# A change to a kernel

A Trainium2 kernel in raw Bass. Each change is traced through the code before it is run; then its result is given, and at the end why.

## The inputs

From the reference program:

~~~python
D_MODEL = 1024
BATCH = 1
SEQ = 512
DEPTH = 2
HEAD_DIM = 64
ATTN_HEADS = 8
ATTN_KV_HEADS = 2
ATTN_GROUP = ATTN_HEADS // ATTN_KV_HEADS
WINDOW = 128
ATTN_BLOCK = 128
ROPE_THETA = 10000.0
RET_HEADS = 4
RET_DK = 64
RET_DV = 64
RET_CHUNK = 128
GLA_HEADS = 4
GLA_DK = 32
GLA_DV = 64
GLA_CHUNK = 64
GLA_GATE_RANK = 16
GLA_GATE_NORMALIZER = 16.0
EPS = 1e-6
ATTN_W = ATTN_HEADS * HEAD_DIM
RET_W = RET_HEADS * RET_DV
GLA_W = GLA_HEADS * GLA_DV
D_MIX = ATTN_W + RET_W + GLA_W
IN_SIZES = (
    ATTN_HEADS * HEAD_DIM, ATTN_KV_HEADS * HEAD_DIM, ATTN_KV_HEADS * HEAD_DIM, ATTN_W,
    RET_HEADS * RET_DK, RET_HEADS * RET_DK, RET_HEADS * RET_DV, RET_W,
    GLA_HEADS * GLA_DK, GLA_HEADS * GLA_DK, GLA_HEADS * GLA_DV, GLA_W,
    GLA_GATE_RANK,
)
D_IN = sum(IN_SIZES)
IN_SPLITS = [int(s) for s in np.cumsum(IN_SIZES)[:-1]]
Q_BLOCK = 128
LN_EPS = 1e-5
RMS_EPS = 1e-5
N_BUCKETS = 32
MAX_DISTANCE = 2048
N_BIAS_COLS = 16
A_HEADS = 4
A_QK = 64
A_V = 128
D_V = 64
def setup_inputs(seed=0):
    out = dict(first_inputs(seed))
    for name, value in second_inputs(seed + 1).items():
        if name != "x":
            out[name + "_2"] = value
    return out
def setup_inputs(seed=0):
    import zlib
    import numpy as np
    out = dict(_drawn_inputs(seed))
    spreads = {}
    factors = {'pre_norm_gain': 3.238,
     'post_norm_gain': 5.763,
     'attn_sinks': 8.0,
     'gla_gate_b': 8.0,
     'gla_norm_gain': 7.901,
     'ev_lambda_2': 3.077,
     'ev_subln_2': 8.0,
     'od_cmp_pe_2': 7.821,
     'od_q_norm_2': 8.0,
     'od_kv_norm_2': 8.0,
     'ffn_conv_b_2': 8.0}
    for name, (base, spread) in spreads.items():
        noise = np.random.default_rng([zlib.crc32(name.encode()), seed]).standard_normal(out[name].shape)
        drawn = base * np.exp(spread * noise) if base else spread * noise
        out[name] = jnp.asarray(drawn.astype(out[name].dtype))
    for name, factor in factors.items():
        out[name] = (out[name] * factor).astype(out[name].dtype)
    return out
~~~

## The kernel

This version passes the check below. Parts that the changes do not touch are left out, as marked.

~~~python
from contextlib import ExitStack
import numpy as np
import concourse.bass as bass
from concourse import mybir
F32 = mybir.dt.float32
F32R = mybir.dt.float32r
I32 = mybir.dt.int32
ACT = mybir.ActivationFunctionType
ALU = mybir.AluOpType
AX = mybir.AxisListType
P = 128
T = 512
B = 128
# ... lines 14 to 82 left out
class Side:
    def __init__(self):
        self.given, self.taken, self.last = {}, {}, None
        self.job = self.seg = self.turn = self.group = self.sq = self.step = 0
# ... lines 87 to 92 left out
    def after(self, sem, n=1):
# ... lines 94 to 102 left out
def build(nc, io, cst, out, stop=None):
    ctx = ExitStack()
    with ctx:
# ... lines 106 to 116 left out
        S = sb("S", [2, WIDEST])
# ... lines 118 to 150 left out
        PS = ctx.enter_context(nc.psum_tensor("PS", [P, 8, T], F32))
# ... lines 152 to 254 left out
        at_scores, at_scaled, at_exp, at_probs, at_turned, at_turn_free, at_values, at_mixed = (
            sem(f"at_{n}") for n in ("scores", "scaled", "exp", "probs", "turned", "turn_free", "values", "mixed"))
# ... lines 257 to 261 left out
        swa_scores, swa_scaled, swa_exp, swa_recip, swa_probs, swa_turned, swa_turn_free, swa_values, swa_mixed = (
            sem(f"swa_{n}") for n in ("scores", "scaled", "exp", "recip", "probs", "turned", "turn_free", "values", "mixed"))
        ret_scores, ret_masked, ret_values, ret_mixed = (sem(f"ret_{n}") for n in ("scores", "masked", "values", "mixed"))
        gla_far, gla_far_free, gla_own, gla_near, gla_weighed, gla_values, gla_mixed, gla_sums = (
            sem(f"gla_{n}") for n in ("far", "far_free", "own", "near", "weighed", "values", "mixed", "sums"))
# ... lines 267 to 297 left out
        def turned_halves(jobs, cos, sin):
            return [dict(j, how="halves", then=lambda of: dict(kind="N", chunks=[], of=of, cos=cos, sin=sin, by="dve", how="turn"))
# ... lines 300 to 420 left out
        def unit(groups, turns, values, dst, scale, joint=False, diff=False, gates=None, late=False):
# ... lines 422 to 433 left out
            return dict(groups=groups, turns=turns, values=values, dst=dst, scale=scale, joint=joint, diff=diff, gates=gates,
# ... lines 435 to 445 left out
            for t in range(4):
                for b in range(NB):
                    k0 = max(0, b - 1)
                    n = (b + 1 - k0) * B
                    got.append(dict(t=t, b=b, n=n, q=[half(AQ + t, h, b * B, B) for h in range(2)],
                                    k=[half(AK + (t // 2 + h) % 2, h, k0 * B, n) for h in range(2)], bias=WINDOW[:, 2 * B - n:2 * B],
                                    values=[ztok(AV, kb, 64 * (t // 2), 64) for kb in range(k0, b + 1)]))
            return got
        RET_STEPS = [(t, jb) for t in range(2) for jb in range(NB)]
        MIX_SLOTS = 18
        def block_range(n):
            return range(n // B)
        def even_units():
            got = []
            for h0 in (0, 2):
                for b in UNIT_BLOCKS:
                    n = (b + 1) * B
                    bias = back(BFULL4[:, h0:h0 + 2, :], b * B + 127, n)
                    groups = [group([[half(QA + 2 * m + h0 // 2, h, b * B, B)] for h in range(2)],
                                    [[half(KA + 2 * m + h0 // 2, h, 0, n)] for h in range(2)], n, bias) for m in range(2)]
                    turns = fours([(a, kb * B, B) for kb in range(b + 1) for a in range(2)])
                    values = [(a, ztok(VA + h0 + a, kb, 0, P)) for kb in range(b + 1) for a in range(2)]
                    got.append(unit(groups, turns, values, H[:, h0:h0 + 2, b * B:b * B + B], 64 ** -0.5, diff=True))
            for t in range(2):
                for b in UNIT_BLOCKS:
                    groups, turns, values, c = [], [], [], 0
                    for br, view in ((0, BWIN), (1, BD4), (2, BD16)):
                        k0 = max(0, b - 1) if br == 0 else 0
                        n = (b + 1 - k0) * B
                        groups.append(group([[half(BQ + 2 * br + t, h, b * B, B)] for h in range(2)],
                                            [[half(BK + 2 * br + t, h, k0 * B, n)] for h in range(2)],
                                            n, back(view[:, 2 * t:2 * t + 2, :], (b - k0) * B + 127, n), side=br == 0))
                        for kb in range(k0, b + 1):
                            for a in range(2):
                                turns.append((a, c + (kb - k0) * B, B))
                                values.append((a, ztok(BV + 2 * br + t, kb, 64 * a, 64)))
                        c += n
                    got.append(unit(groups, fours(turns), values, H[:, 4 + t, b * B:b * B + B], 64 ** -0.5, joint=True))
            return got
        def odd_units():
            got = []
            for t in range(4):
                g = t // 2
                for b in UNIT_BLOCKS:
                    n = (b + 1) * B
                    q = [[half(CQT + t, h, b * B, B)] for h in range(2)]
                    rows = [slice(64 * a, 64 * a + 64) for a in range(2)]
                    groups = [group(Z[:, CQT + t, b * B:b * B + B], KCB[:, 62 * g:62 * g + 62], 31,
                                    back(BFULL8[:, 2 * t:2 * t + 2, :], B * b + 480, 31, 16), side=True)]
                    bias = back(BFULL8[:, 2 * t:2 * t + 2, :], B * b + 511, n)
                    groups += [group(q, [[Z[r, kt + (g + a) % 2, 0:n]] for a, r in enumerate(rows)], n, bias) for kt in (SK, WK)]
                    values = [(a, VC[:, g, :]) for a in range(2)]
                    turns = []
                    for br, vt in ((0, SV), (1, WV)):
                        for kb in range(b + 1):
                            for a in range(2):
                                turns.append((a, 31 + br * n + kb * B, B))
                                values.append((a, ztok(vt, kb, 64 * g, 64)))
                    gates = [GATES[:, b * 24 + br * 8 + 2 * t:b * 24 + br * 8 + 2 * t + 2] for br in range(3)]
                    got.append(unit(groups, [[(a, 0, 31) for a in range(2)]] + fours(turns), values,
                                    H[:, t, b * B:b * B + B], 64 ** -0.5, gates=gates, late=b == 0))
            for t in range(4):
                for b in UNIT_BLOCKS:
                    n = (b + 1) * B
                    r0 = [32 * ((2 * t + a) % 4) for a in range(2)]
                    q = [[half(QN + t, a, b * B, B), Z[r0[a]:r0[a] + 32, QR + t // 2, b * B:b * B + B]] for a in range(2)]
                    k = [[half(KN + t, a, 0, n), Z[r0[a]:r0[a] + 32, KR, 0:n]] for a in range(2)]
                    bias = back(CAUSAL, b * B + 127, n).unsqueeze(1).broadcast_to([P, 2, n])
                    turns = fours([(a, kb * B, B) for kb in range(b + 1) for a in range(2)])
                    values = [(a, ztok(MV + t, kb, 64 * a, 64)) for kb in range(b + 1) for a in range(2)]
                    got.append(unit([group(q, k, n, bias)], turns, values, H[:, 4 + t, b * B:b * B + B], 96 ** -0.5))
            return got
        LOWS_AT = {True: {17: (0, 1, 2, 3, 4)},
                   False: {22: (0,), 23: (1,), 24: (2,), 25: (3,), 28: (4,), 32: (5,), 33: (6,)}}
        HIGHS_AT = {True: {18: (0, 1), 19: (2, 3, 4)},
                    False: {21: (0,), 22: (1,), 23: (2,), 24: (3,), 26: (4,), 30: (5,), 34: (6,)}}
        UNITS = {"even_mix": even_units(), "odd_mix": odd_units()}
        OWNER, TURN_BANK = [], []
        def turns_collected(at):
            return max((n + 1 for n in range(at) if TURN_BANK[n] == TURN_BANK[at]), default=0)
        def count_units():
            n_unit = n_score = n_scaled = n_exp = n_prob = n_value = 0
            mains, sides, filled = [], [], {}
            for u in UNITS["even_mix"] + UNITS["odd_mix"]:
                u["n"], n_unit = n_unit, n_unit + 1
                u["se"] = u["n"] % 4 if u["n"] < len(UNITS["even_mix"]) else 4 + u["n"] % 8
                u["before"] = filled.get(u["se"])
                filled[u["se"]] = u
                for g in u["groups"]:
                    seen = sides if g["side"] else mains
                    g["free"] = (seen[-1] if seen else 0) if g["side"] else (seen[-2] if len(seen) > 1 else 0)
                    g["bank"] = 4 if g["side"] else 2 * (len(mains) % 2)
                    n_score, n_scaled = n_score + 2, n_scaled + 2
                    g["ready"], g["count"] = n_score, n_scaled
                    seen.append(n_scaled)
                n_exp += len(u["softmaxes"])
                n_prob += len(u["softmaxes"]) if not u["diff"] else 4
                n_value += 2
                u["exps"], u["probs"], u["done"] = n_exp, n_prob, n_value
                u["maxima"] = [n_scaled - 1 + a for a in range(2)] if u["joint"] else \
                    [g["count"] - 1 + a for g in u["groups"] for a in range(2)]
# ... lines 547 to 553 stand in the diff
            places = {4 * pair + i for i in range(4)}
            return max(n for n, u in enumerate(units) if any((u["place"] + i) % 10 in places for i in range(len(u["turns"]))))
        stages = [("mod", 0)]
        for l in range(LAYERS):
            stages += [(s, l) for s in ("prenorm", "proj", "mix", "out")][0 if l else 1:]
        stages += [("even_in", 0), ("even_mix", 0), ("even_out", 0), ("up", 0), ("down", 0),
                   ("odd_in", 0), ("odd_up", 0), ("odd_mix", 0), ("odd_out", 0), ("up", 1), ("down", 1)]
        if stop:
            stages = stages[:stages.index(stop) + 1]
        else:
            stages += [("store", 0)]
        def jobs_of(s, l):
            plans = {"mix": lambda: mod_steps(l), "proj": lambda: first_jobs(l),
                     "out": lambda: out_jobs(io["w_out"][l], 8, "copy"), "even_in": even_jobs,
                     "even_out": lambda: out_jobs(io["ev_w_out_2"][0], 6, "res"),
                     "odd_in": odd_jobs, "odd_up": mla_jobs,
                     "odd_out": lambda: out_jobs(io["od_w_out_2"][0], 8, "res"),
                     "up": lambda: up_jobs(l), "down": lambda: down_jobs(l)}
            return plans[s]() if s in plans else []
        N_HI = sum(len(inputs_of(s)) for s, _ in stages if s != "store")
        LINEAR = ("proj", "out", "even_in", "even_out", "up", "down", "odd_in", "odd_up", "odd_out")
        BANKS = {"mod": len(VECTORS) + KD + len(HOT_CUTS), "mix": 4}
        IDLE = {"mod": 5, "prenorm": 4, "out": 6, "even_out": 7, "down": 7, "odd_out": 7, "odd_in": 3}
        HEADS_OF = {("up", 0): 0, ("odd_in", 0): 1, ("up", 1): 2, ("store", 0): 3}
        TAILS = ("out", "even_out", "down", "odd_out")
        HOLDS = ("proj", "even_in", "odd_up")
        N_CENTRED, LAG = 4, 3
        THREE = [("even_in", 0), ("up", 0), ("odd_in", 0), ("up", 1)]
        BEFORE_THREE = [stages[n - 1] for n in range(1, len(stages)) if stages[n] in THREE]
        def squares_before(s, l):
            n = {"mod": KD, "mix": 4, "even_mix": 4, "odd_in": 5}
            return sum(KD if t in TAILS or (t, m) == ("prenorm", 1) else n.get(t, 0)
                       for t, m in stages[:stages.index((s, l))])
        def used_before(s, l):
            return sum(KD - 2 for t, _ in stages[:stages.index((s, l))] if t in TAILS + ("mod",))
        def reused(base, k):
            return base + max(1, k - 2)
        GROUPS = [[(4, 1, 0), (2, 0, 16)], [(2, 1, 16)]]
        GROUP_STEPS = [[(3, 3, 2, 3, 2, 3), (3, 2, 3)], [(2, 2, 2, 2, 0, 0), (0, 0, 0)]]
        def group_count(l, g):
            return sum(len(x) for x in GROUPS[:l]) + g + 1
        def steps_through(l, g):
            return KD + 3 + sum(len(mod_steps(x)) for x in range(l)) + sum(sum(x) for x in GROUP_STEPS[l][:g + 1])
        def split_chunks():
            c, landed, n_jobs, n_used, got = 0, [0] * SLOTS, 0, 0, []
            turn, freed = 0, [None, None, None]
            for s, l in stages:
                n_jobs += BANKS.get(s, 0)
                first = len(got)
                for j in jobs_of(s, l):
                    for i, parts in enumerate(j["chunks"]):
                        landed[c % SLOTS] += 16 * len(parts)
                        if j["kind"] == "F":
                            last = i == len(j["chunks"]) - 1
                            n_used += not last
                            done = (acc_ready, n_jobs + 1) if last else (w_used, n_used)
                            third = (s, l) in THREE and len(got) == first + 1
                            pair, turn = (2, turn) if third else (turn, 1 - turn)
                            got.append((RING[:, c % SLOTS, 0:parts[0][2], :], (loaded[c % SLOTS], landed[c % SLOTS]), c,
                                        pair, freed[pair]))
                            freed[pair] = done
                        c += 1
                    n_jobs += j["kind"] not in ("M", "N")
            return got
        N_CONST = [0]
        BIAS_IN = {"even_mix": 16 * 4, "odd_in": 16 * 6, "odd_up": 16 * 6, "odd_mix": 16 * 7}
        C_IN = 16 * 3
        ROWS_IN = 16 * sum(len(g) for g in VECTORS[1:])
        block = ctx.enter_context(nc.Block())
        @block.gpsimd
        def _(pool):
            n_const = [0]
            def load(dst, src):
                n_const[0] += 1
                pool.dma_start(dst, src).then_inc(const_in, 16)
            pool.dma_start(HOT, cst["onehot"]).then_inc(hot_in, 16)
            pool.dma_start(TABLE[0:32, :], io["rel_bias_2"]).then_inc(hot_in, 16)
            pool.wait_ge(pe_met, 1)
            pool.wait_ge(dve_met, 1)
# ... lines 633 to 690 left out
        def _(pe):
# ... lines 692 to 742 left out
            def last_sums(mean, squares):
# ... lines 744 to 746 left out
                pe.wait_ge(sq_ready, squares + KD)
                mm(MSQ_PS, ONES_D, SQS[:, (KD - 1) % 2, :], start=False, stop=True).then_inc(me.signals(msq_ready), 1)
            def square_sum(k, ring, squares):
                pe.wait_ge(sq_ready, squares + k + 1)
# ... lines 751 to 780 left out
                    elif j["kind"] == "F":
                        k, total = 0, sum(parts[0][2] for parts in j["chunks"])
                        for parts in j["chunks"]:
                            nk, i2 = parts[0][2], pairs[at_split[0]]
                            landed[at_chunk[0] % SLOTS] += 16 * len(parts)
                            at_chunk[0] += 1
                            at_split[0] += 1
                            pe.wait_ge(w_split, at_split[0])
                            for i in range(nk):
                                if meet and j is jobs[0] and k == NF - 4:
                                    pe.wait_ge(act_met, meet)
                                    pe.wait_ge(dve_met, meet)
                                if n_taken < n_inputs and (k >= n_taken or j["src"] is not src):
                                    n = 1 if j["src"] is src else n_inputs - n_taken
                                    pe.wait_ge(lo_ready, me.after(lo_ready, n))
                                    n_taken += n
                                ins = products(bank, i2, i, k, k == total - 1, j["src"])
                                k += 1
                            if k < total:
                                ins.then_inc(me.signals(w_used), 1)
                    elif j["kind"] == "G":
                        w, nk = slot(j["chunks"][0])
                        if s == "odd_in":
                            pe.wait_ge(x_shifted, 2 * KD)
                        n = len(j["reads"])
                        for k0 in range(0, n, 4):
                            for q in range(4):
                                ins = mm(bank[32 * q:32 * q + m, :], w[:, (k0 + q) % nk, 0:m], j["reads"][k0 + q],
                                         start=(k0 == 0), stop=(k0 == n - 4))
                    elif j["kind"] == "C":
                        if j["kv"] == 0 and j["h"] == 0:
                            pe.wait_ge(cmp_ready, me.after(cmp_ready))
                        for a, parts in enumerate(j["chunks"]):
                            w, nk = slot(parts)
                            for i in range(nk):
                                k = 8 * a + i
                                ins = mm(bank[:, 0:62], w[:, i, :], CMPIN[:, j["kv"], k, :], start=(k == 0), stop=(k == 15))
                    elif j["kv"] == 0:
                        w, nk = slot(j["chunks"][0])
                        for i in range(2):
                            ins = mm(bank[:, 0:62], w[:, i, :], H1[:, i, :], start=(i == 0), stop=(i == 1))
                    else:
                        w, nk = slot(j["chunks"][0])
                        for g in range(2):
                            for i in range(2):
                                ins = mm(bank[0:31, g * 64:g * 64 + 64], H1[:, i, 31 * g:31 * g + 31], w[:, i, 0:64],
                                         start=(i == 0), stop=(i == 1))
                    done(ins)
            def head_sums(ones, n, squares, of):
                for i in range(n):
                    bank = begin("act")
                    pe.wait_ge(sq_ready, squares + i + 1)
                    done(mm(bank, ones, of[:, i, :], start=True, stop=True))
            def attention(units):
                def scores(u, g):
                    if g["free"]:
                        pe.wait_ge(at_scaled, g["free"])
                    if u["gates"] and g["side"]:
                        mm(PS[:, g["bank"], 0:2 * g["n"]], g["q"], g["k"], start=True, stop=True).then_inc(at_scores, 2)
                        return
                    last = len(g["q"][0]) - 1
                    for k in range(last + 1):
                        for a in range(2):
                            out = PS[:, g["bank"], a * g["n"]:(a + 1) * g["n"]] if g["side"] else PS[:, g["bank"] + a, 0:g["n"]]
                            if g["side"] and a:
                                pe.wait_ge(at_scores, g["ready"] - 1)
                            ins = mm(out, g["q"][a][k], g["k"][a][k], start=(k == 0), stop=(k == last))
                            if k == last:
                                ins.then_inc(at_scores, 1)
                def turn(u, i):
                    if i == 0:
                        pe.wait_ge(at_probs, u["probs"])
                    at = u["turn"] + i
                    if turns_collected(at):
                        pe.wait_ge(at_turn_free, turns_collected(at))
                    buf = SE[u["se"]]
                    for x, (a, c, w) in enumerate(u["turns"][i]):
                        c += a * u["width"]
                        ins = nc.tensor.transpose(PS[0:w, TURN_BANK[at], x * B:x * B + B], buf[:, c:c + w], IDN)
# ... lines 860 to 867 stand in the diff
                    for a in range(2) if u["diff"] else [None]:
# ... lines 869 to 875 stand in the diff
                def head_sums():
                    pe.wait_ge(at_scaled, units[-1]["groups"][-1]["count"])
                    for k in range(4):
                        pe.wait_ge(sq_ready, n_sq + k + 1)
                        ins = mm(PS[32 * k:32 * k + 32, 0, :], ONES_128[:, 0:32], SQ4[:, k, :], start=True, stop=True)
                    ins.then_inc(sub_sums, 1)
                def head_rstd():
                    pe.wait_ge(sub_rstd, 1)
                    for k in range(4):
                        r = slice(32 * k, 32 * k + 32)
                        ins = mm(PS[:, k, :], ONES_128[r, :], RSUB[r, :], start=True, stop=True)
                    ins.then_inc(sub_spread, 1)
                even = units is UNITS["even_mix"]
                n = len(units)
                for i in range(-1, n + 4):
                    turns = range(len(units[i - 3]["turns"])) if 0 <= i - 3 < n else []
                    groups = units[i + 1]["groups"] if i + 1 < n else []
                    for x in range(max(len(turns), len(groups))):
                        if x < len(turns):
                            turn(units[i - 3], x)
                        if x < len(groups):
                            scores(units[i + 1], groups[x])
                    if 0 <= i - 4 < n:
                        values(units[i - 4])
                    if even and i == 16:
                        head_sums()
                    if even and i == 17:
                        head_rstd()
            def swa_lane(l):
                todo, n0 = swa_pairs(), 16 * l
                def scores(i):
                    u = todo[i]
                    for a in range(2):
                        if n0 + i:
                            pe.wait_ge(swa_scaled, 2 * (n0 + i) - 1 + a)
                        mm(PS[:, a, 0:u["n"]], u["q"][a], u["k"][a], start=True, stop=True).then_inc(swa_scores, 1)
                def turn(i):
                    nb = todo[i]["n"] // B
                    pe.wait_ge(swa_probs, 2 * (n0 + i + 1))
                    if n0 + i:
                        pe.wait_ge(swa_turn_free, n0 + i)
                    for a in range(2):
                        for c in range(nb):
                            ins = nc.tensor.transpose(PS[:, 4, (a * nb + c) * B:(a * nb + c + 1) * B],
                                                      pair_e(i % 3, a, 2 * B)[:, c * B:c * B + B], IDN)
                    ins.then_inc(swa_turned, 1)
                def values(i):
                    u = todo[i]
                    nb = u["n"] // B
                    pe.wait_ge(swa_turn_free, n0 + i + 1)
                    if n0 + i:
                        pe.wait_ge(swa_mixed, n0 + i)
                    for c in range(nb):
                        for a in range(2):
                            ins = mm(PS[64 * a:64 * a + 64, 5, 0:B], u["values"][c], PAIR_ET[:, i % 3, a, c, :],
                                     start=(c == 0), stop=(c == nb - 1))
                            if c == nb - 1:
                                ins.then_inc(swa_values, 1)
                scores(0)
                yield
                for i in range(MIX_SLOTS):
                    if i + 1 < len(todo):
                        scores(i + 1)
                    if i >= 2:
                        values(i - 2)
                    yield
                    if 0 <= i - 1 < len(todo):
                        turn(i - 1)
                    yield
            def state_lane(l):
                def gate_logits():
                    bank = begin("dve")
                    for tt in range(NB):
                        ins = mm(bank[:, tt * B:tt * B + B], Z[:, GAT, tt * B:tt * B + B], GWB[l], start=True, stop=True)
                    done(ins)
                def running_sums():
                    pe.wait_ge(gla_to_pe, me.after(gla_to_pe))
                    bank = begin("act")
# ... lines 954 to 1110 left out
            def gla_head_sums(squares, l):
                pe.wait_ge(mod_added, group_count(l, len(GROUPS[l]) - 1))
                for i in range(2):
                    pe.wait_ge(sq_ready, squares + i + 1)
# ... lines 1115 to 1125 left out
            for n_met, (s, l) in enumerate(stages, 1):
# ... lines 1127 to 1188 left out
                elif s in ("even_mix", "odd_mix"):
                    attention(UNITS[s])
# ... lines 1191 to 1217 left out
        def _(act):
# ... lines 1219 to 1315 left out
                            act.wait_ge(halves_used, n_halves[0] - 3)
                        to = HALVES[n_halves[0] % 4]
                        n_halves[0] += 1
                        for q in range(4):
                            other = 32 * (q ^ 1)
                            fn(to[32 * q:32 * q + 32, :], bank[other:other + 32, :], ACT.Copy).then_inc(me.signals(act_step), 1)
                        fn(j["dst"], bank, ACT.Copy).then_inc(me.signals(acc_free_act), 1)
                    elif how == "gates":
                        act.wait_ge(gates_open, j["l"] + 1)
                        for q in range(4):
                            r = slice(32 * q, 32 * q + m)
                            fn(j["dst"][r, :], bank[r, :], ACT.Copy).then_inc(me.signals(act_step if q < 3 else acc_free_act), 1)
                    elif how == "silu":
                        fn(j["dst"], bank, ACT.Silu).then_inc(me.signals(acc_free_act), 1)
                    elif how == "shift":
                        for a, to in enumerate((j["dst"], j["second"])):
                            r = slice(64 * a, 64 * a + 64)
                            fn(to[0:64, :], bank[r, :], ACT.Copy).then_inc(me.signals(act_step), 1)
                            fn(to[64:128, 0:T - 1], bank[r, 1:T], ACT.Copy) \
                                .then_inc(me.signals(acc_free_act if a else act_step), 1)
                    elif how == "rstd":
                        a = 0 if j["first"] == 0 else 1
                        fn(NORM_RS[:, a, :], bank, ACT.Ln, bias=EPS5).then_inc(me.signals(acc_free_act), 1)
                        if a:
                            act.wait_ge(*me.last)
                            fn(NORM_RS, NORM_RS, ACT.Exp, scale=-0.5).then_inc(me.signals(rstd_ready), 1)
                    elif how == "swap":
                        for a in range(2):
                            fn(j["second"][64 - 64 * a:128 - 64 * a, :], bank[64 * a:64 * a + 64, :], ACT.Copy) \
                                .then_inc(me.signals(act_step), 1)
                        fn(j["dst"], bank, ACT.Copy).then_inc(me.signals(acc_free_act), 1)
                    elif how == "sigmoid":
                        fn(j["to"], bank[:, 0:96], ACT.Sigmoid).then_inc(me.signals(acc_free_act), 1)
                    elif how == "turned":
                        fn(j["to"], bank[:, 0:j["to"].shape[1]], ACT.Copy).then_inc(me.signals(acc_free_act), 1)
                    elif how == "gelu":
                        act.wait_ge(*me.last)
                        fn(H1[:, j["h"], :], bank[:, 0:62], ACT.Gelu_apprx_tanh).then_inc(me.signals(acc_free_act), 1)
                    elif how == "kct":
                        fn(KCB, X[:, 0, 0:124], ACT.Copy, scale=0.0).then_inc(me.signals(act_step), 1)
                        act.wait_ge(*me.last)
                        for n in range(4):
                            g, a = n // 2, n % 2
                            r, c = slice(64 * a, 64 * a + 64), 62 * g + 31 * a
                            fn(KCB[r, c:c + 31], bank[r, 31 * g:31 * g + 31], ACT.Copy) \
                                .then_inc(me.signals(act_step if n < 3 else acc_free_act), 1)
                    elif how == "vc":
                        fn(VC, bank[0:31, 0:128].rearrange("p (g d) -> p g d", g=2), ACT.Copy) \
                            .then_inc(me.signals(acc_free_act), 1)
                    elif how == "conv":
                        fn(GPAD[:, n % 2, 2:T + 2], bank, ACT.Copy).then_inc(me.signals(acc_free_act), 1)
                        n += 1
                weights(min(at_split[0] + (3 if to_three else 2), upto))
                if tail is not None and jobs[0]["how"] == "res":
                    act.wait_ge(mean_ready, me.after(mean_ready))
                    fn(MEAN2, MEAN_PS, ACT.Square).then_inc(me.signals(mean_sq), 1)
                    me.after(msq_ready)
                    act.wait_ge(var_ready, me.after(var_ready))
                    rstd(RS, RS, EPS5)
                elif tail is not None:
                    act.wait_ge(msq_ready, me.after(msq_ready))
                    rstd(RS, MSQ_PS, EPS6)
            def attention(units):
                def exp(u, i):
                    act.wait_ge(at_scaled, u["maxima"][i])
                    a, c, w, at = u["softmaxes"][i]
                    c += a * u["width"]
                    x = SE[u["se"]][:, c:c + w]
                    fn(x, x, ACT.Exp, bias=UNIT_MAX[u["n"] % 3][:, at:at + 1], scale=-1.0,
                        accum_out=UNIT_DEN[u["n"] % 3][:, at:at + 1]).then_inc(at_exp, 1)
                def collect(u, i):
                    four, at, ring = u["turns"][i], u["turn"] + i, u["ring"] + i
                    w = four[0][2]
                    act.wait_ge(at_turned, at + 1)
                    if ring >= 10:
                        act.wait_ge(at_values, OWNER[ring - 10]["done"])
                    fn(ET_SLOTS[(u["place"] + i) % 10][0:w, 0:len(four), :],
                        PS[0:w, TURN_BANK[at], 0:len(four) * B].rearrange("p (x q) -> p x q", x=len(four)), ACT.Copy) \
# ... lines 1394 to 1400 stand in the diff
                    for k in range(4):
                        fn(SQ4[:, k, :], H[:, k, :], ACT.Square).then_inc(me.signals(sq_ready), 1)
                def head_rstd():
                    act.wait_ge(sub_sums, 1)
                    fn(RSUB, PS[:, 0, :], ACT.Ln, bias=EPS5).then_inc(me.signals(act_step), 1)
                    act.wait_ge(*me.last)
                    fn(RSUB, RSUB, ACT.Exp, scale=-0.5).then_inc(me.signals(sub_rstd), 1)
                def high(k):
                    act.wait_ge(*me.last)
# ... lines 1410 to 1419 stand in the diff
                        if x < len(exps):
# ... lines 1421 to 1426 stand in the diff
                        high(k)
                    for c in range(2):
                        if i - 5 >= max(place_left(units, chunks[at_split[0] + a][3]) for a in range(c + 1)):
                            weights(at_split[0] + c + 1)
            def swa_lane(l):
                todo, n0 = swa_pairs(), 16 * l
                def exps(i):
                    n = todo[i]["n"] + 1
                    for a in range(2):
                        at = 2 * (i % 3) + a
                        act.wait_ge(swa_scaled, 2 * (n0 + i) + a + 1)
                        fn(pair_e(i % 3, a, n), PAIR_S[:, i % 3, a, 0:n], ACT.Exp, bias=NMAX[:, at:at + 1], scale=-1.0,
                            accum_out=DEN[:, at:at + 1]).then_inc(me.signals(swa_exp), 1)
                def collect(i):
                    nb = todo[i]["n"] // B
                    act.wait_ge(swa_turned, n0 + i + 1)
                    fn(PAIR_ET[:, i % 3, :, 0:nb, :], PS[:, 4, 0:2 * nb * B].rearrange("p (a b q) -> p a b q", a=2, b=nb), ACT.Copy) \
                        .then_inc(me.signals(swa_turn_free), 1)
                def mixed(i):
                    t, b = todo[i]["t"], todo[i]["b"]
                    act.wait_ge(swa_values, 2 * (n0 + i + 1))
                    fn(H[:, t, b * B:b * B + B], PS[:, 5, 0:B], ACT.Copy).then_inc(me.signals(swa_mixed), 1)
                def normalise(i):
                    n, r = todo[i]["n"], i % 3
                    act.wait_ge(swa_recip, n0 + i + 1)
                    for a in range(2):
                        e = pair_e(r, a, n)
                        fn(e, e, ACT.Copy, scale=RDEN[:, 2 * r + a:2 * r + a + 1]).then_inc(me.signals(swa_probs), 1)
                for i in range(MIX_SLOTS):
                    if i < len(todo):
                        exps(i)
                    if 0 <= i - 1 < len(todo):
                        normalise(i - 1)
                    yield
                    if i >= 2:
                        mixed(i - 2)
                    if 0 <= i - 1 < len(todo):
                        collect(i - 1)
                    yield
            def state_lane(l):
                def log_decays():
                    me.emptied_by("dve")
                    act.wait_ge(gla_to_act, me.after(gla_to_act))
                    fn(z(TMP), z(TMP), ACT.Exp, scale=-1.0).then_inc(me.signals(act_step), 1)
                    act.wait_ge(*me.last)
                    fn(z(TMP), z(TMP), ACT.Ln, bias=ONE).then_inc(me.signals(gla_act), 1)
                def running_sums():
                    bank = take()
                    fn(z(BT), bank, ACT.Copy).then_inc(me.signals(acc_free_act), 1)
                def decays():
                    act.wait_ge(gla_to_act, me.after(gla_to_act))
                    fn(z(Q1)[:, B:T], z(Q1)[:, B:T], ACT.Exp).then_inc(me.signals(act_step), 1)
                    fn(z(Q2), z(Q2), ACT.Exp).then_inc(me.signals(act_step), 1)
                    fn(GK1, GK1, ACT.Exp).then_inc(me.signals(gla_act), 1)
                def ret_mix(t):
                    act.wait_ge(ret_values, 2 * (8 * l + 4 * t + 4))
                    fn(H[:, 4 + t, :], PS[:, 6, :], ACT.Copy).then_inc(me.signals(ret_mixed), 1)
                def within(qb):
                    for keys in GK2[qb % 2]:
                        act.wait_ge(keys_to_exp, me.after(keys_to_exp))
                        fn(keys, keys, ACT.Exp).then_inc(me.signals(keys_exp), 1)
                    act.wait_ge(gla_to_act, me.after(gla_to_act))
                    fn(GPROD[qb % 2], GPROD[qb % 2], ACT.Exp).then_inc(me.signals(gla_act), 1)
                def far(qb):
                    for jb in range(qb):
                        act.wait_ge(gla_far, 6 * l + (0, 0, 1, 3)[qb] + jb + 1)
                        fn(GS[jb], PS[:, 2 + ((0, 2, 5, 9)[qb] + jb) % 2, :], ACT.Copy).then_inc(me.signals(gla_far_free), 1)
                def near_kept(qb):
                    act.wait_ge(gla_summed, NB * l + qb + 1)
                    fn(GPROD[qb % 2][:, 0:2, :], PS[:, 2 + ((0, 2, 5, 9)[qb] + qb + 1) % 2, 0:2 * P].rearrange("p (t j) -> p t j", t=2),
                       ACT.Copy).then_inc(gla_kept, 1)
                def mod_copied(g):
                    act.wait_ge(mod_used, steps_through(l, g))
                    rows = 32 * GROUPS[l][g][0]
                    fn(RS[0:rows, :], PS[0:rows, 7, :], ACT.Copy).then_inc(me.signals(mod_rows), 1)
                def gla_mix(qb):
                    act.wait_ge(gla_values, 2 * (NB * l + qb + 1))
                    fn(H[:, 6:8, qb * B:qb * B + B], PS[:, 6, 0:2 * B].rearrange("p (a i) -> p a i", a=2), ACT.Copy) \
                        .then_inc(me.signals(gla_mixed), 1)
# ... lines 1506 to 1580 left out
            for n_met, (s, l) in enumerate(stages, 1):
# ... lines 1582 to 1643 left out
                elif s in ("even_mix", "odd_mix"):
                    if s == "odd_mix":
                        act.preload_act_table_set(LN_EXP)
                    attention(UNITS[s])
# ... lines 1648 to 1683 left out
        def _(dve):
# ... lines 1685 to 1731 left out
            def squared(n, squares):
                dve.wait_ge(sq_ready, squares + n)
# ... lines 1734 to 1770 left out
            def linear(jobs, l, tail=None, hold=False, three=False, to_three=False):
                n, upto = 0, at_split[0] + sum(len(j["chunks"]) for j in jobs if j["kind"] == "F") if hold else len(chunks)
                weights(at_split[0] + 1)
                for i, j in enumerate(jobs):
# ... lines 1775 to 1785 left out
                    if j["kind"] == "N":
                        {"turn": turned_by_halves, "windows": windows, "norms": norms}[j["how"]](j)
# ... lines 1788 to 1823 left out
            def attention(units):
                def scaled(u):
# ... lines 1826 to 1828 left out
                    if u["n"] >= 3:
                        dve.wait_ge(at_exp, every[u["n"] - 3]["exps"])
# ... lines 1831 to 1841 left out
                def normalise(u):
                    buf, den, rden = SE[u["se"]], UNIT_DEN[u["n"] % 3], UNIT_RDEN[u["n"] % 2]
                    dve.wait_ge(at_exp, u["exps"])
# ... lines 1845 to 1856 left out
                    if u["diff"]:
# ... lines 1858 to 1874 left out
                n, every, even = len(units), UNITS["even_mix"] + UNITS["odd_mix"], units is UNITS["even_mix"]
                for i in range(n + 2):
                    if i < n:
                        scaled(units[i])
                    if i >= 2:
                        normalise(units[i - 2])
                    if even and i == 17:
                        head_scaled()
                    if i == n + 1 and not even:
                        weights(at_split[0] + 1)
                    for k in LOWS_AT[even].get(i, ()):
                        low(k, H[:, k, :], None, HI_MIXED)
                        if even and k == 1:
# ... lines 1888 to 2095 left out
            def angles(which):
# ... lines 2097 to 2100 left out
                for n in which:
                    r, c, turns = z(23 + 3 * n), z(24 + 3 * n), z(25 + 3 * n)
# ... lines 2103 to 2105 left out
                    ts(turns, r, float(1 / (2 * np.pi)), whole, ALU.mult, ALU.add).then_inc(me.signals(dve_step), 1)
                    dve.wait_ge(*me.last)
                    ts(turns, turns, whole, None, ALU.subtract).then_inc(me.signals(dve_step), 1)
                    for part in parts:
                        dve.wait_ge(*me.last)
                        stt(r, turns, -part, r, ALU.mult, ALU.add).then_inc(me.signals(dve_step), 1)
# ... lines 2112 to 2118 left out
            for n_met, (s, l) in enumerate(stages, 1):
# ... lines 2120 to 2183 left out
                elif s in ("even_mix", "odd_mix"):
                    dve.wait_ge(bias_in, BIAS_IN[s])
                    attention(UNITS[s])
# ... lines 2187 to 2289 left out
~~~

## The check

Each version is built for the chip and then run in the instruction-level simulator with its race detector on. The run must end, and the outputs must be finite and agree with the reference within bounds. A version can fail by a data race, a semaphore race, a deadlock, NaN or inf, wrong values, a read of memory that it has not written, or a refusal by the build. The simulator fills memory that was never written with NaN and refuses most reads of bytes that still belong to an earlier tile.

## Change 1, to the kernel above

~~~diff
--- before.py
+++ after.py
@@ -547,7 +547,10 @@
                 u["turn"], u["ring"] = len(TURN_BANK), len(OWNER)
                 u["place"] = u["ring"] + (4 if u["n"] < len(UNITS["even_mix"]) else 0)
                 OWNER.extend([u] * len(u["turns"]))
-                TURN_BANK.extend(5 + (u["turn"] + i) % 2 for i in range(len(u["turns"])))
+                odd = u["n"] >= len(UNITS["even_mix"])
+                TURN_BANK.extend(5 + (u["turn"] + i) % (3 if odd else 2) for i in range(len(u["turns"])))
+                u["out"] = PS[:, 4, B + B * (u["n"] % 2):2 * B + B * (u["n"] % 2)] if odd else \
+                    PS[:, 7, 2 * B * (u["n"] % 2):2 * B * (u["n"] % 2) + 2 * B]
                 u["turned"] = len(TURN_BANK)
         count_units()
         def place_left(units, pair):
@@ -860,8 +863,8 @@
                     ins.then_inc(at_turned, 1)
                 def values(u):
                     pe.wait_ge(at_turn_free, u["turned"])
-                    if u["n"]:
-                        pe.wait_ge(at_mixed, u["n"])
+                    if u["n"] > 1:
+                        pe.wait_ge(at_mixed, u["n"] - 1)
                     blocks = [(ET_SLOTS[(u["place"] + i) % 10][0:w, x, :]) for i, four in enumerate(u["turns"])
                               for x, (a, c, w) in enumerate(four)]
                     last = len(blocks) - 2
@@ -869,7 +872,7 @@
                         for i, ((b, v), probs) in enumerate(zip(u["values"], blocks)):
                             if a is not None and b != a:
                                 continue
-                            out = PS[:, 7, b * B:b * B + B] if u["diff"] else PS[64 * b:64 * b + 64, 7, 0:B]
+                            out = u["out"][:, b * B:b * B + B] if u["diff"] else u["out"][64 * b:64 * b + 64, 0:B]
                             ins = mm(out, v, probs, start=(i < 2), stop=(i >= last))
                             if i >= last:
                                 ins.then_inc(at_values, 1)
@@ -1394,7 +1397,7 @@
                         .then_inc(at_turn_free, 1)
                 def mixed(u):
                     act.wait_ge(at_values, u["done"])
-                    out = PS[:, 7, 0:2 * B].rearrange("p (a q) -> p a q", a=2) if u["diff"] else PS[:, 7, 0:B]
+                    out = u["out"].rearrange("p (a q) -> p a q", a=2) if u["diff"] else u["out"][:, 0:B]
                     fn(u["dst"], out, ACT.Copy).then_inc(me.signals(at_mixed), 1)
                 def squares():
                     act.wait_ge(*me.last)
@@ -1410,10 +1413,6 @@
                     inputs([H[:, k, :]], even and k < 4, k, HI_MIXED)
                 n, even = len(units), units is UNITS["even_mix"]
                 for i in range(n + 5):
-                    if 0 <= i - 5 < n:
-                        mixed(units[i - 5])
-                    if even and i == 13:
-                        squares()
                     exps = range(len(units[i - 1]["softmaxes"])) if 0 <= i - 1 < n else []
                     turns = range(len(units[i - 3]["turns"])) if 0 <= i - 3 < n else []
                     for x in range(max(len(exps), len(turns))):
@@ -1421,6 +1420,10 @@
                             exp(units[i - 1], x)
                         if x < len(turns):
                             collect(units[i - 3], x)
+                    if 0 <= i - 5 < n:
+                        mixed(units[i - 5])
+                    if even and i == 13:
+                        squares()
                     if even and i == 16:
                         head_rstd()
                     for k in HIGHS_AT[even].get(i, ()):
~~~

### Trace

1. The diff, hunk by hunk.
- Hunk 1: odd units' `TURN_BANK` rotates over banks 5, 6, 7 (`% 3`), even units keep 5, 6. New `u["out"]`: odd units use bank 4, columns 128:256 or 256:384 by parity of `u["n"]`; even units use bank 7, columns 0:256 or 256:512.
- Hunk 2: the PE `values` wait on `at_mixed` drops from `u["n"]` to `u["n"] - 1`, for `u["n"] > 1`.
- Hunk 3: the values matmuls write `u["out"]`.
- Hunk 4: ACT `mixed` reads `u["out"]`.
- Hunks 5 and 6: `mixed(units[i - 5])` and `squares()` move behind the `exp`/`collect` loop of the same trip.

2. Unit counts. `UNIT_BLOCKS` is left out. `NB` is T/B = 4, and `head_sums` at `i == 16` waiting on `units[-1]` fits 16 even units (n = 0..15) and 32 odd ones (n = 16..47). Units 0..7 are `diff`, 8..15 `joint`, 16..31 gated, 32..47 the last kind. `at_mixed` rises by 1 per unit, so value k means `mixed` of units 0..k-1 completed.

3. Shapes. A bank is 512 fp32 columns. Even `out`: parity 1 gives `PS[:, 7, 256:512]`; with `diff`, `b * B:b * B + B` gives 256:384 and 384:512, in bounds. Odd `out` is 128 wide, and no odd unit is `diff`, so `[64 * b:64 * b + 64, 0:B]` fits. In bank 4 the gated side scores take `0:2 * g["n"]` = 0:62, below column 128. PE writes and ACT reads of fp32 PSUM are legal. Each `out` region is fully written with `start=(i < 2)` before `mixed` reads it, behind `act.wait_ge(at_values, u["done"])`.

4. Does the weaker wait still protect the bytes? `values(u)` overwrites the half last used by unit n-2. It waits `at_mixed >= n - 1`, that is `mixed` of units 0..n-2. Unit 2 waits for 1, which covers `mixed(0)`; unit 15 waits for 14, covering `mixed(13)`. The same-byte write-after-read is ordered.

5. Does it protect the bank? `mixed(n-1)` reads the other half of bank 7 over all 128 partitions, and `values(n)` writes all four quadrants of bank 7. The Trainium skill, page "PSUM — Partial Sum Buffer", states that two engines on one bank and quadrant collide even at disjoint columns, and that guards go by bank, not by address. The waits of `values(u)` are `at_turn_free >= u["turned"]` and `at_mixed >= n - 1`. The trips by hand:
- PE runs `values(units[i - 4])`: unit 0 in trip 4, unit 1 in trip 5.
- ACT runs `collect(units[i - 3])` and `mixed(units[i - 5])`: `collect(1)` in trip 4, `collect(2)` then `mixed(0)` in trip 5.
- `values(1)`: `u["n"] > 1` is false, so there is no `at_mixed` wait. Its one wait, `at_turn_free >= turned(1)`, is met by ACT's trip 4.
So PE's writes to `PS[:, 7, 256:512]` are ordered after ACT trip 4 only, while `mixed(0)` reads `PS[:, 7, 0:256]` in ACT trip 5.

6. Is there an order the other way, `mixed(0)` after `values(1)`? `mixed(0)` waits `at_values >= 2`, unit 0 only. Before it in ACT trip 5 stand `exp(4)`, waiting on `at_scaled` for unit 4 (scores from PE trip 3), and `collect(2)`, waiting `at_turned >= at + 1` for unit 2's last turn, issued in PE trip 5 just before `values(1)`. The `ring >= 10` wait names an owner ten slots back, older than unit 1 or not applying yet: units 0..2 of a diff head hold at most 2 turns each. Nothing makes ACT wait for `values(1)`.

7. Does an indirect wait order `values(1)` after `mixed(0)`? In PE trip 5, `scores(6)` waits `at_scaled >= g["free"]`, a count from unit 5; DVE's `scaled(5)` waits `at_exp` of unit 2 (ACT trip 3), behind `normalise(2)` needing the same. `turn(2)` waits `at_probs` of unit 2 and `turns_collected`, at most an earlier `collect` of ACT trip 5, all ahead of `mixed(0)` in ACT's queue. None reaches `mixed(0)`. The timing brings them together: after unit 2's last transpose PE starts `values(1)` at once, and ACT does one `collect` copy and then, behind any further `exp` of unit 4, `mixed(0)`. The old `pe.wait_ge(at_mixed, u["n"])` was the line that kept bank 7 to one engine, and it is gone. This is an unordered PE write and ACT read of bank 7.

8. Middle and last even trips. Unit 9: `values(9)` in PE trip 13 waits `at_mixed >= 8`, while `mixed(8)` runs in ACT trip 13, unordered in the same way. Unit 15 against `mixed(14)` likewise. The pair recurs on every unit.

9. Odd units in bank 4. `values(17)` (columns 256:384) against `mixed(16)` (128:256) is the same pair. In addition, the side scores `PS[:, 4, 0:62]` of unit i+1 wait only `at_scaled >= g["free"]`, not `at_mixed`, and DVE reads those scores from bank 4 while PE may write values there or ACT may read them; the DVE read lines are left out. Accumulation bits: matmuls complete in program order, a values group is issued without a side-score matmul between its members, and its two halves lie in different quadrants, so no `start=True` clears an open group.

10. Three turn banks. `turns_collected(at)` takes the last earlier turn in the same bank, so reuse waits for its `collect`. The first odd turn in bank 7 has no predecessor and so no wait; the even units' last use of bank 7 is `mixed(15)`, several stages earlier, and the lines between the stages are left out.

11. Deadlock from the moved `mixed`? `collect` waits `at_values` of the owner ten slots back. With up to 5 turns per gated unit, the last turn of unit u may need `values(u-2)`, issued in the PE trip before, which waits `at_mixed >= u - 3`, `mixed(u-4)`, done in an earlier ACT trip. `values(u)` in trip u+4 needs `mixed(u-2)` from ACT trip u+3. No cycle forms.

12. `squares()` at `i == 13` still follows `mixed(8)` and begins with `act.wait_ge(*me.last)`, covering the writes to `H[:, 0:4]` by units 0..7. `high(k)` still comes after `mixed` in its trip, so its `me.last` is the same increment as before.

13. Weighing. Bytes, shapes, counts and progress close in steps 3, 4, 11 and 12. The first fault met is in `even_mix`: `values(1)` writing bank 7 with no order against `mixed(0)` reading it, missing on every schedule and repeated per unit. The bank 4 sharing in `odd_mix` comes later. The columns are disjoint, so a detector working purely by address could let it through; with bank conflicts counted as races, the forecast is a data race on PSUM bank 7.

Verdict before the run: it fails with a data race (chance of passing: 14 in 100).

### Result

The version failed with a data race.

~~~text
PsumBankConflict: PSUM bank conflict (core 0): PE WRITE(PS) and the earlier Activation READ(PS) both use PSUM bank 7, partitions 0-31, and nothing orders them: the earlier instruction is Activation instruction #710 and engine PE is only synchronized with Activation instructions through #702.
Prior Instruction I-12306 : ACT Activation wait:S[at_values]>=2 out=[dt.float32@H_50_set+128:[[4096, 128], [512, 2], [1, 128]]] in=[dt.float32@PS_set+3584:[[4096, 128], [1, 256]], 0, 1, 0] func=ActivationFunctionType.Copy  update:S[at_mixed]++1
Current Instruction I-4814 :  PE Matmult wait:S[at_turn_free]>=3 out=[dt.float32@PS_set+3840:[[4096, 128], [1, 128]]] in=[dt.float32@ETW5_98_set:[[512, 128], [1, 128]], dt.float32@Z_51_set+4096:[[17408, 128], [1, 128]]] start_tensor_calc=True stop_tensor_calc=False tile_size=(128, 128) tile_position=(0, 0) 
~~~

## Why change 1 failed

Another version passed the same check. Against the failing version (the hunks that bear on the fault; one other is left out):

~~~diff
--- before.py
+++ after.py
@@ -525,7 +525,7 @@
             return max((n + 1 for n in range(at) if TURN_BANK[n] == TURN_BANK[at]), default=0)
         def count_units():
             n_unit = n_score = n_scaled = n_exp = n_prob = n_value = 0
-            mains, sides, filled = [], [], {}
+            mains, sides, filled, read = [], [], {}, {4: 0, 7: 0}
             for u in UNITS["even_mix"] + UNITS["odd_mix"]:
                 u["n"], n_unit = n_unit, n_unit + 1
                 u["se"] = u["n"] % 4 if u["n"] < len(UNITS["even_mix"]) else 4 + u["n"] % 8
@@ -547,10 +547,10 @@
                 u["turn"], u["ring"] = len(TURN_BANK), len(OWNER)
                 u["place"] = u["ring"] + (4 if u["n"] < len(UNITS["even_mix"]) else 0)
                 OWNER.extend([u] * len(u["turns"]))
-                odd = u["n"] >= len(UNITS["even_mix"])
-                TURN_BANK.extend(5 + (u["turn"] + i) % (3 if odd else 2) for i in range(len(u["turns"])))
-                u["out"] = PS[:, 4, B + B * (u["n"] % 2):2 * B + B * (u["n"] % 2)] if odd else \
-                    PS[:, 7, 2 * B * (u["n"] % 2):2 * B * (u["n"] % 2) + 2 * B]
+                TURN_BANK.extend(5 + (u["turn"] + i) % 2 for i in range(len(u["turns"])))
+                latent = u["n"] >= len(UNITS["even_mix"]) + 16
+                u["values_bank"] = 4 if latent and u["n"] % 2 else 7
+                u["mixed_before"], read[u["values_bank"]] = read[u["values_bank"]], u["n"] + 1
                 u["turned"] = len(TURN_BANK)
         count_units()
         def place_left(units, pair):
@@ -863,8 +863,8 @@
                     ins.then_inc(at_turned, 1)
                 def values(u):
                     pe.wait_ge(at_turn_free, u["turned"])
-                    if u["n"] > 1:
-                        pe.wait_ge(at_mixed, u["n"] - 1)
+                    if u["mixed_before"]:
+                        pe.wait_ge(at_mixed, u["mixed_before"])
                     blocks = [(ET_SLOTS[(u["place"] + i) % 10][0:w, x, :]) for i, four in enumerate(u["turns"])
                               for x, (a, c, w) in enumerate(four)]
                     last = len(blocks) - 2
@@ -872,7 +872,7 @@
                         for i, ((b, v), probs) in enumerate(zip(u["values"], blocks)):
                             if a is not None and b != a:
                                 continue
-                            out = u["out"][:, b * B:b * B + B] if u["diff"] else u["out"][64 * b:64 * b + 64, 0:B]
+                            out = PS[:, 7, b * B:b * B + B] if u["diff"] else PS[64 * b:64 * b + 64, u["values_bank"], 0:B]
                             ins = mm(out, v, probs, start=(i < 2), stop=(i >= last))
                             if i >= last:
                                 ins.then_inc(at_values, 1)
@@ -1397,7 +1397,7 @@
                         .then_inc(at_turn_free, 1)
                 def mixed(u):
                     act.wait_ge(at_values, u["done"])
-                    out = u["out"].rearrange("p (a q) -> p a q", a=2) if u["diff"] else u["out"][:, 0:B]
+                    out = PS[:, 7, 0:2 * B].rearrange("p (a q) -> p a q", a=2) if u["diff"] else PS[:, u["values_bank"], 0:B]
                     fn(u["dst"], out, ACT.Copy).then_inc(me.signals(at_mixed), 1)
                 def squares():
                     act.wait_ge(*me.last)
~~~

The change put consecutive even units in the two halves of bank 7 and weakened the PE wait to `if u["n"] > 1: pe.wait_ge(at_mixed, u["n"] - 1)`. The message names the pair. I-12306 waits `at_values>=2` and reads 256 columns from `PS_set+3584` (7 × 512): `mixed` of unit 0. I-4814 writes `PS_set+3840` (3584 + 256): the first matmul of `values` for unit 1. It has no `at_mixed` wait, only `at_turn_free>=3`, met by a `collect` that stands ahead of `mixed(0)` on ACT (#702 against #710). The columns are disjoint; the bank and quadrants are shared. Before the change, `pe.wait_ge(at_mixed, u["n"])` kept the two apart.

The rule comes from the Trainium skill, page "PSUM — Partial Sum Buffer", and the message agrees: two engines on one bank and quadrant collide even at disjoint columns. A chip would be harmed where they overlap: `PSUM_COLLISION`, status 1004, mostly wrong data for the reader.

The repair is a cure. `u["mixed_before"], read[u["values_bank"]] = read[u["values_bank"]], u["n"] + 1` and `pe.wait_ge(at_mixed, u["mixed_before"])` make `values` wait for the last `mixed` of its own bank; unit 1 waits for 1. Overlap remains only across banks: `4 if latent and u["n"] % 2 else 7`.

The trace in hindsight. The forecast was right. Steps 5 to 7 decided it, naming the pair that the message reports. One detail in steps 6 and 7 is false: PE does not start `values(1)` at once after unit 2's last transpose. The loop issues `turn` and then `scores` for each `x`, so scores of unit 6 stand between the two. How many `exp` stand between ACT's one `collect` and `mixed(0)` in step 7 rests on the left-out count of `softmaxes`. Neither point touches the missing order. Steps 2 and 6 rested on the left-out `UNIT_BLOCKS`; `at_turn_free>=3` gives units 0 and 1 three turns together, within step 6's bound. Steps 9 and 10 rested partly on left-out lines and were not run, the check stopping in `even_mix`. The passing version has neither: it puts values in bank 4 only for odd-numbered latent units (n ≥ 32), whose groups are built without `side`, and turns rotate over banks 5 and 6. The result settles step 13's doubt: the detector counts conflicts by bank, not by address.

To carry over. When a change double-buffers PSUM by placing two outputs in different columns of one bank and relaxes the wait by one unit, check that the PE write is still ordered against the other engine's read of that bank and quadrant; disjoint columns do not separate them.
